# A change to a kernel

A Trainium2 kernel in raw Bass. Each change is traced through the code before it is run; then its result is given, and at the end why.

## The inputs

From the reference program:

~~~python
D_MODEL = 1024
BATCH = 1
SEQ = 256
DEPTH = 2
GRID_W = 64
CTX_LEN = 256
EPS = 1e-6
MLSTM_HEADS = 8
MLSTM_DQK = 64
MLSTM_DV = 64
MLSTM_CONV = 3
MLSTM_CHUNK = 64
DIFF_HEADS = 4
DIFF_DQK = 64
DIFF_DV = 128
ROPE_BASE = 10000.0
Q_BLOCK = 128
CONV_WIDTH = 31
D_FF = 2816
N_EXPERTS = 8
TOP_K = 2
D_FF_EXPERT = 2816
MOE_BLOCK = 128
MQK = MLSTM_HEADS * MLSTM_DQK
MV = MLSTM_HEADS * MLSTM_DV
MG = 4 * MLSTM_HEADS
DQK = DIFF_HEADS * 2 * DIFF_DQK
DVW = DIFF_HEADS * DIFF_DV
OFF_MQ = 0
OFF_MK = OFF_MQ + MQK
OFF_MV = OFF_MK + MQK
OFF_MO = OFF_MV + MV
OFF_MG = OFF_MO + MV
OFF_DQ = OFF_MG + MG
OFF_DK = OFF_DQ + DQK
OFF_DV = OFF_DK + DQK
IN0_WIDTH = OFF_DV + DVW
MIX0_WIDTH = MV + DVW
F32 = jnp.float32
CHUNK = 64
N_MIXERS = 2
MIX_WIDTH = D_MODEL // 2
SGU_CHUNK = 128
SGU_HEADS = 4
SGU_HEAD_DIM = MIX_WIDTH // SGU_HEADS
CONV_WIDTH_2 = 3
N_MEM = 256
XA_HEADS = 4
XA_HEAD_DIM = MIX_WIDTH // XA_HEADS
N_EXPERTS_2 = 16
N_GROUPS = 4
GROUP_SIZE = N_EXPERTS_2 // N_GROUPS
def setup_inputs(seed=0):
    out = dict(first_inputs(seed))
    for name, value in second_inputs(seed + 1).items():
        if name != "x":
            out[name + "_2"] = value
    return out
def setup_inputs(seed=0):
    import zlib
    import numpy as np
    out = dict(_drawn_inputs(seed))
    spreads = {}
    factors = {'sgu_ln_g_2': 5.386, 'sgu_ln_b_2': 15.381, 'sgu_b_2': 8.0}
    for name, (base, spread) in spreads.items():
        noise = np.random.default_rng([zlib.crc32(name.encode()), seed]).standard_normal(out[name].shape)
        drawn = base * np.exp(spread * noise) if base else spread * noise
        out[name] = jnp.asarray(drawn.astype(out[name].dtype))
    for name, factor in factors.items():
        out[name] = (out[name] * factor).astype(out[name].dtype)
    return out
~~~

## The kernel

This version passes the check below. Parts that the changes do not touch are left out, as marked.

~~~python
from contextlib import ExitStack
import numpy as np
import concourse.bass as bass
from concourse import mybir
P = 128
F32 = mybir.dt.float32
ALU = mybir.AluOpType
ACT = mybir.ActivationFunctionType
AX = mybir.AxisListType
D = 1024
KC = D // P
T = 256
TT = T // P
# ... lines 14 to 16 left out
FSTEP = 256
NSTEP = FF // FSTEP
NE1 = 8
NE2 = 16
NG = 4
GS = NE2 // NG
NSTEP2 = (D // 2) // FSTEP
MH, MD = 8, 64
# ... lines 25 to 30 left out
ALPHA = 4 ** 0.25
GR = 40
CAP = 96
LAG = 3
RING = 4
QUAD = 32
NBANK = 4
class Moe:
    def __init__(self, name, bins, experts, halves):
        self.name, self.bins, self.experts, self.halves = name, bins, experts, halves
        self.steps = experts * halves
        self.blocks = bins * self.steps
        self.rounds = self.blocks * 3 // 4
        self.before = {}
    def counts(self):
        n = {name: self.rounds for name in ("upped", "silued", "hidden", "turned_h", "hidden_turned")}
        n |= {name: KC * self.bins // 4 for name in ("gathered", "gather_taken")}
# ... lines 48 to 54 stand in the diff
    def home(self, i, c):
        return divmod(3 * i + c, 4)
    def done_in(self, i):
        return (3 * i + 2) // 4
    def ended(self, r):
        return [i for i in range(self.blocks) if self.done_in(i) == r]
# ... lines 61 to 65 left out
MOE1 = Moe("1", NE1, 1, NSTEP)
MOEA = Moe("A", NG, GS, NSTEP2)
MOEB = Moe("B", NG, GS, NSTEP2)
MOES = (MOE1, MOEA, MOEB)
for _name in MOE1.counts():
    for _i, _m in enumerate(MOES):
        _m.before[_name] = sum(o.counts()[_name] for o in MOES[:_i])
def plan_stream():
# ... lines 74 to 77 left out
    g_at, pos, filled = {}, 0, [0] * RING
# ... lines 79 to 108 left out
GAP5 = ["mod1_10", "mod1_11"]
# ... lines 110 to 114 left out
def lagged(chunks):
    out = []
    for i, f in enumerate(chunks):
        out += [f] + ([f"{chunks[i - 1]}T"] if i else [])
    return out + [f"{chunks[-1]}T"]
def plan_banks():
# ... lines 121 to 126 left out
    names += lagged(GAP1)
    names += [f"wo{n}{t}" for n in range(2) for t in range(TT)] + lagged(GAP2) + lagged(GAP3)
    names += [f"{w}{c}{j}" for c in range(2) for w in ("pa", "pg") for j in range(2)]
# ... lines 130 to 141 stand in the diff
    bank_of = plan_banks()
    with ExitStack() as ctx:
        def sb(name, shape, dt=F32):
            return ctx.enter_context(nc.sbuf_tensor(name, shape, dt))
        sems = {}
        def sem(name):
            if name not in sems:
                sems[name] = ctx.enter_context(nc.semaphore(name))
            return sems[name]
# ... lines 151 to 153 left out
        X = sb("X", [P, TT, D])
        XN = sb("XN", [P, TT, D])
        TOK = sb("TOK", [P, TT, D])
# ... lines 157 to 160 left out
        ident = sb("ident", [P, P])
# ... lines 162 to 170 left out
        T1 = carve(wide, 2 * D, KC, T)
        RS = carve(wide, 4 * D, 4, D)
        pack = T2[:, :, :].rearrange("p k t -> p (k t)")[:, 0:4 * P].rearrange("p (a n) -> p a n", a=4)
        PCOL = sb("PCOL", [P, 4, P])
        CT = sb("CT", [P, KC, 2])
        MODX = sb("MODX", [P, 2, 48])
        MODC = sb("MODC", [P, 16])
        SCL = sb("SCL", [P, 5, KC])
        mskf = sb("mskf", [P, 3, P])
# ... lines 180 to 186 stand in the diff
        chosen = sb("chosen", [P, TT, NE1])
        place = sb("place", [P, TT, NE1 + 1])
        sgt = sb("sgt", [P, NG, 3, GS])
        sgm = sb("sgm", [P, NG, 2])
        bplace = sb("bplace", [P, TT])
        bgates = sb("bgates", [P, TT, GS])
        sgates = sb("sgates", [P, 2, GS])
        flag = sb("flag", [P, 4], mybir.dt.int32)
        SG = sb("SG", [P, 2, FSTEP])
        H = sb("H", [P, 2, FSTEP])
# ... lines 197 to 231 left out
        diags = carve(XNf, 0, NDIAG, P)
        SGC = carve(dreg, 2304, 2, NCH)
# ... lines 234 to 239 stand in the diff
        PTM = carve(T2f, D + 4 * P, 4, P)
        PM2 = carve(T2f, D, 2, P)
        PTM2 = carve(T2f, D + 4 * P, 2, P)
        CBf = CB[:, :, :].rearrange("p k n -> p (k n)")
        CQ = carve(CBf, 0, KC, QUAD)
        quad_rows = CBf[:, KC * QUAD:KC * QUAD + P]
        first_parts = carve(T1[:, :, :].rearrange("p k t -> p (k t)"), 0, 4, NCH)
        parts = (SG[:, :, :].rearrange("p a n -> p (a n)"), CBf[:, KC * QUAD + P:KC * QUAD + P + NCH])
        upper = CBf[:, 0:P]
        ones = CBf[:, P:2 * P]
        slots2 = carve(CBf, 2 * P, 2, P)
        homes = CBf[:, 4 * P:6 * P]
        chunks = carve(CBf, 6 * P, 2, CAP)
# ... lines 253 to 293 left out
        last_output.update(dq="dq1", dk="dkc1", dv="dvc1", gates="fg", mk="mkc1", mq="mq1", mv="mvc1", mo="mo1")
# ... lines 295 to 304 left out
        def spilled(eng, m):
            eng.wait_ge(sem("flag_ready"), 1 + MOES.index(m))
# ... lines 307 to 313 left out
        def second_pass(eng, m, first, steps, tail, end=False):
# ... lines 315 to 318 left out
            with eng.If(spilled(eng, m) > 0):
# ... lines 320 to 327 left out
                if end:
                    eng.wait_ge(sem(f"baton{m.name}"), 1 + 2 * m.bins * baton_bin(m))
        @block.sync
        def _(sp):
# ... lines 332 to 359 left out
            def dense_loads(w1, w3, w2):
                for st in range(NSTEP):
# ... lines 362 to 365 left out
                    else:
                        sp.wait_ge(sem("upped"), TT * (st - RING + 1))
# ... lines 368 to 370 left out
                    if st >= RING:
                        sp.wait_ge(sem("down_done"), TT * (st - RING + 1))
                    sp.dma_start(dring[:, s, :, :], w2[f, :].rearrange("(j p) n -> p j n", p=P)).then_inc(sem(f"down_in{s}"), 16)
                for st in range(NSTEP):
                    holder[st % RING] = ("upped", TT * (st + 1))
            def expert_loads(m, w1, w3, w2, updated):
# ... lines 377 to 380 left out
                def up(i):
# ... lines 382 to 385 left out
                    else:
                        sp.wait_ge(sem("moe_upped"), m.before["upped"] + m.done_in(i - RING) + 1)
# ... lines 388 to 390 left out
                def down(i):
                    s = i % RING
                    e, f = columns(i)
                    if i >= RING:
                        sp.wait_ge(sem("moe_down_done"), m.before["down_done"] + i - RING + 1)
# ... lines 396 to 410 left out
            def second_loads(m, w1, w3, w2):
                with sp.If(spilled(sp, m) > 0):
# ... lines 413 to 424 left out
                    sp.wait_ge(sem(f"baton{m.name}"), 1 + 2 * m.bins * baton_bin(m))
            load("mod0_0")
            sp.dma_start(X[:, :, :], A["x"][0].rearrange("(t p) d -> p t d", p=P)).then_inc(sem("x_loaded"), 16)
            load("mod0_1")
            sp.dma_start(TOK[:, :, :], A["ctx"][0].rearrange("(t p) d -> p t d", p=P)).then_inc(sem("ctx_loaded"), 16)
# ... lines 430 to 447 left out
            sp.dma_start(out[0].rearrange("(t p) d -> p t d", p=P), X[:, :, :]).then_inc(sem("stored"), 16)
            sp.wait_ge(sem("stored"), 16)
        @block.gpsimd
        def _(pool):
            cnt = {}
            def step(ins, name="pool_step"):
# ... lines 454 to 459 stand in the diff
            step(pool.memset(quad_rows, 0.0))
            for g in range(4):
                i = pool.memset(quad_rows[QUAD * g:QUAD * g + 1, :], 1.0)
            step(i, "quads_made")
            step(pool.memset(gbias[:, :], 0.0))
            for d in range(2):
                for w in range(2):
                    pool.dma_start(gbias[32 * d:32 * d + 8, w:w + 1],
                                   A["l0_mlstm_gate_b"][16 * d + 8 * w:16 * d + 8 * w + 8].rearrange("(n a) -> n a", a=1)
                                   ).then_inc(sem("consts_in"), 16)
            for i, n in enumerate(("l0_lambda_q1", "l0_lambda_k1", "l0_lambda_q2", "l0_lambda_k2")):
# ... lines 471 to 477 stand in the diff
            step(pool.memset(onesr, 1.0))
            step(pool.memset(WG[:, :, :, :], 0.0), "gate_pad")
# ... lines 480 to 504 left out
            def rows_after(v, loads):
                pool.wait_ge(sem("x_updated"), v)
                for s, lo, a, n in loads:
                    pool.dma_start(RS[:, s, lo:lo + n], row(a, n)).then_inc(sem("params_in"), 16)
            pool.wait_ge(sem("x_updated"), 1)
            pool.dma_start(TOK[:, :, :], A["mem_2"][0].rearrange("(t p) d -> p t d", p=P)).then_inc(sem("mem_loaded"), 16)
# ... lines 511 to 515 left out
            last = int(GAP5[1][5:])
# ... lines 517 to 519 left out
            wait_output(pool, GAP5[-1] + "T")
            step(pool.memset(CBf[:, 0:2 * P], 1.0))
            step(pool.affine_select(out=upper, in_=upper, compare_op=ALU.is_ge, fill=0.0, base=-1,
# ... lines 523 to 533 stand in the diff
            rows_after(5, [(0, 0, A["ln2_b_2"][0], D), (1, 0, A["ln1_g_2"][1], D), (2, 0, A["ln1_b_2"][1], D)])
            pool.wait_ge(sem("x_updated"), 6)
            step(pool.memset(hT2[:, :, 0:2], 0.0), "margins")
            rows_after(6, [(3, 0, A["ln2_g_2"][1], D), (0, 0, A["ln2_b_2"][1], D)])
        @block.tensor
        def _(pe):
            def bank_for(name):
                b, n = bank_of[name]
                if n:
                    pe.wait_ge(sem(f"bank_read{b}"), n)
                return banks[b]
            def filled(ins, name):
                ins.then_inc(sem(f"bank_ready{bank_of[name][0]}"), 1)
# ... lines 547 to 553 left out
            def operand_chunk(k, fresh):
                if fresh and k % 2 == 0:
                    pe.wait_ge(sem("turned_read"), 4 * (turn[0] - 1) + k // 2 + 1)
# ... lines 557 to 743 left out
            def mlstm_values(h):
# ... lines 745 to 748 left out
                for d in range(2):
                    pe.wait_ge(sem("mlstm_weighted"), 2 * h + d + 1)
                    for t in range(TT):
                        ps = parts[d][t]
                        for n, (s, at) in enumerate(ps):
                            lo = (2 * d + t) * (MD + 1)
# ... lines 755 to 780 left out
            def dense_ffn():
                nu = TT * NSTEP
                for i in range(nu + 2):
                    if i < nu:
                        st, t = divmod(i, TT)
                        s = st % RING
                        if t == 0:
                            pe.wait_ge(sem(f"pair_in{s}"), 32 * (st // RING + 1))
# ... lines 789 to 795 left out
                    if i >= 2:
                        st, t = divmod(i - 2, TT)
                        s = st % RING
                        if t == 0:
                            pe.wait_ge(sem(f"down_in{s}"), 16 * (st // RING + 1))
# ... lines 801 to 805 left out
                        m.then_inc(sem("down_done"), 1)
# ... lines 807 to 814 left out
            def moe(m, src):
                xg = XGS[m.name]
                upto = lambda name, n: pe.wait_ge(sem(f"moe_{name}"), m.before[name] + n)
                half = 4 * CAP
                def gather(n):
                    at, k = divmod(n, KC)
                    o = banks[3] if at else banks[4 + n % 4]
                    if at:
                        upto("gather_taken", n)
                    elif n >= 4:
                        upto("gather_taken", n - 3)
                    for t in range(TT):
                        if m is MOE1:
# ... lines 828 to 833 stand in the diff
                    for b in range(m.bins):
                        for r in range(3):
                            at = 2 * CAP * b + 32 * r
                            for t in range(TT):
                                i = pe.matmul(banks[2][:, (3 * b + r) * GS:(3 * b + r + 1) * GS],
                                              PMG[:, t * 2 * half + at:t * 2 * half + at + P], gates[:, t, b * GS:(b + 1) * GS],
                                              start=t == 0, stop=t == 1)
                    i.then_inc(sem("moe_slot_gated"), 1)
                def up(r):
                    for i in sorted({i for i, _ in m.pieces(r)}):
                        pe.wait_ge(sem(f"moe_up_in{i % RING}"), m.before["up_in"] + 32 * (i // RING + 1))
# ... lines 845 to 866 left out
                def down(i):
                    b, q = divmod(i, m.steps)
                    first, last = q == 0, q == m.steps - 1
                    pe.wait_ge(sem(f"moe_down_in{i % RING}"), m.before["down_in"] + 16 * (i // RING + 1))
# ... lines 871 to 873 left out
                    def part(c, h, j, g):
# ... lines 875 to 887 left out
                    part(2, 0, 1, 3).then_inc(sem("moe_down_done"), 1)
                def turn_places(b):
# ... lines 890 to 894 left out
                    for h in range(2):
                        for t in range(TT):
                            i = pe.transpose(banks[3][:, (2 * h + t) * P:(2 * h + t + 1) * P], PMS[:, t, h * P:(h + 1) * P], ident[:, :])
                    i.then_inc(sem("moe_places_turned"), 1)
                def scatter(b, p, o):
                    t, h = divmod(p, 2)
                    upto("places_taken", b + 1)
                    upto("ys_ready", b + 1)
                    if o is banks[3] and 4 * b + p:
# ... lines 904 to 910 stand in the diff
                    slot_gates()
                final = m.bins - 1
# ... lines 913 to 964 left out
            def banks_read_before(name):
                i = list(bank_of).index(name)
                for b in range(NBANK):
                    pe.wait_ge(sem(f"bank_read{b}"), len([q for q in range(i) if q % NBANK == b]))
# ... lines 969 to 1012 left out
                    tok_unit(f"pw2{n}{t}", T2, t, w, fresh=n == t == 0)
            mod_jobs(GAP5)
# ... lines 1015 to 1041 stand in the diff
            pe.wait_ge(sem("x_updated"), 4)
            turn_job(X)
            for n in range(2):
                w = chunk_in(f"za{n}")
                for t in range(TT):
                    tok_unit(f"za{n}{t}", T1, t, w, fresh=n == t == 0)
# ... lines 1048 to 1095 left out
            for b in range(2):
                o = bank_for(f"tokT{b}")
                for j in range(2):
                    for t in range(TT):
                        c = 2 * b + j
                        m = pe.transpose(o[:, j * T + t * P:j * T + (t + 1) * P], TOK[:, t, c * P:(c + 1) * P], ident[:, :])
                filled(m, f"tokT{b}")
            pe.wait_ge(sem("cat_ready"), 1)
            for n in range(2):
                w = chunk_in(f"woA{n}")
                for t in range(TT):
# ... lines 1107 to 1113 stand in the diff
            pe.wait_ge(sem("x_updated"), 6)
            turn_job(X)
            for n in range(4):
                w = chunk_in(f"zb{n}")
                for j in range(2):
                    feat_unit(f"zb{n}{j}", T1, j, w, fresh=n == j == 0)
            memory_attention(1, XH)
            pe.wait_ge(sem("cat_ready"), 2)
            for n in range(2):
                w = chunk_in(f"woB{n}")
                for t in range(TT):
# ... lines 1125 to 1131 stand in the diff
            moe(MOEB, X)
        @block.scalar
        def _(act):
            cnt = {}
            def step(ins, name="act_step"):
                cnt[name] = cnt.get(name, 0) + 1
                ins.then_inc(sem(name), 1)
                act.wait_ge(sem(name), cnt[name])
            def take(name):
                b, n = bank_of[name]
                act.wait_ge(sem(f"bank_ready{b}"), n + 1)
                return banks[b]
            def freed(ins, name):
                ins.then_inc(sem(f"bank_read{bank_of[name][0]}"), 1)
# ... lines 1146 to 1150 left out
            def operand(dst, scl=None, shf=None, ready=True):
# ... lines 1152 to 1163 left out
                act.wait_ge(sem("turned_read"), cnt["turned_read"])
# ... lines 1165 to 1177 left out
            def mod_parts(name):
# ... lines 1179 to 1184 left out
                act.wait_ge(sem(f"bank_read{bank_of[name][0]}"), bank_of[name][1] + 1)
                act.activation(sm[:, 500:501], sm[:, 500:501], ACT.Copy).then_inc(sem("parts_taken"), 1)
# ... lines 1187 to 1194 left out
            act.wait_ge(sem("consts_in"), 16 * 14)
# ... lines 1196 to 1198 left out
            act.wait_ge(sem(f"bank_read{bank_of['ig'][0]}"), bank_of["ig"][1] + 1)
# ... lines 1200 to 1202 left out
            act.wait_ge(sem(f"bank_read{bank_of['fg'][0]}"), bank_of["fg"][1] + 1)
# ... lines 1204 to 1206 left out
            for i, n in enumerate(("mk0", "mk1", "mkc0", "mkc1", "mq0", "mq1")):
# ... lines 1208 to 1210 left out
                if n[1] == "k":
                    lo = 0 if "c" in n else T
# ... lines 1213 to 1233 left out
            for u in range(2 * DH):
# ... lines 1235 to 1241 left out
                if u >= 1:
# ... lines 1243 to 1245 left out
                    act.activation(PT[:, (u - 1) % 2, :], banks[6][:, :], ACT.Copy).then_inc(sem("diff_prob_turned"), 1)
# ... lines 1247 to 1249 left out
            act.activation(PT[:, 1, :], banks[6][:, :], ACT.Copy).then_inc(sem("diff_prob_turned"), 1)
# ... lines 1251 to 1274 left out
            def evict_tok(name, n, t):
                o = take(f"{name}{n}{t}")
                act.activation(XN[:, t, n * NCH:(n + 1) * NCH], o[:, :], ACT.Copy).then_inc(
                    sem(f"bank_read{bank_of[f'{name}{n}{t}'][0]}"), 1)
# ... lines 1279 to 1294 left out
            def take_turned(i, g, bank):
                act.wait_ge(sem("turned_h"), g + 1)
                if not (isinstance(g, int) and g < 2):
                    act.wait_ge(sem("down_done"), g - 1)
                act.activation(HT[:, i % 2, :, :], bank[:, 0:2 * P].rearrange("p (j n) -> p j n", j=2),
                               ACT.Copy).then_inc(sem("hidden_turned"), 1)
# ... lines 1301 to 1305 left out
            act.wait_ge(sem("down_done"), U_FFN)
            for t in range(TT):
                for n in range(2):
                    act.activation(XN[:, t, n * NCH:(n + 1) * NCH], banks[4 + 2 * t + n][:, :], ACT.Copy).then_inc(
                        sem("sums_taken"), 1)
            act.wait_ge(sem("sums_taken"), 2 * TT)
            act.activation(sm[:, 500:501], sm[:, 500:501], ACT.Copy).then_inc(sem("ys_ready"), 1)
            for f in GAP3:
                mod_parts(f)
            def moe(m, scl=None, shf=None):
                xg = XGS[m.name]
                upto = lambda name, n: act.wait_ge(sem(f"moe_{name}"), m.before[name] + n)
                half = 4 * CAP
# ... lines 1319 to 1341 left out
                def take_round(r):
# ... lines 1343 to 1345 left out
                    act.activation(HQ[:, r % 4, :, :], banks[2][:, 2 * P * (r % 2):2 * P * (r % 2 + 1)].rearrange("p (j n) -> p j n", j=2),
                                   ACT.Copy).then_inc(sem("moe_hidden_turned"), 1)
                def take_bin(b):
# ... lines 1349 to 1351 left out
                    act.activation(PTM[:, :, :], banks[3][:, :].rearrange("p (a n) -> p a n", a=4), ACT.Copy).then_inc(
# ... lines 1353 to 1369 left out
                def take(b, r):
                    act.activation(sgates[:, 0, 0:m.experts], banks[3][:, 2 * P:2 * P + m.experts], ACT.Copy)
                    act.activation(PTM2[:, :, :], banks[3][:, 0:2 * P].rearrange("p (t n) -> p t n", t=TT), ACT.Copy)
                    rows(XG2, banks[0], 0)
                    return rows(XG2, banks[1], 1)
# ... lines 1375 to 1409 left out
            for u in range(2):
# ... lines 1411 to 1414 left out
                act.wait_ge(sem(f"bank_read{bank_of[f'taps{u}'][0]}"), bank_of[f"taps{u}"][1] + 1)
                act.activation(sm[:, 500:501], sm[:, 500:501], ACT.Copy).then_inc(sem("chunk_convolved"), 1)
# ... lines 1417 to 1425 left out
            for b in range(4):
                act.wait_ge(sem("turned"), 4 * turn[0] + b + 1)
                act.activation(XN[:, b % 2, (b // 2) * NCH:(b // 2 + 1) * NCH], banks[4 + b][:, :], ACT.Copy).then_inc(
# ... lines 1429 to 1441 left out
            for f in GAP5:
                mod_parts(f)
# ... lines 1444 to 1450 stand in the diff
            step(m, "router_act")
            moe(MOE1, SCL[:, 4, :], MODX[:, 1, 24:32])
            root()
            operand(T1)
            for n in range(2):
                for t in range(TT):
                    o = take(f"za{n}{t}")
# ... lines 1458 to 1464 left out
            def memory_attention(units):
                for h in range(XH + 1):
# ... lines 1467 to 1475 left out
                    if h:
# ... lines 1477 to 1479 left out
                        act.activation(PMT[:, (h - 1) % 2, :, :], banks[6][:, :].rearrange("p (c t) -> p c t", c=2),
                                       ACT.Copy).then_inc(sem("mem_prob_turned"), 1)
# ... lines 1482 to 1487 left out
                copy_feat(f"tokT{b}", T2[:, 2 * b:2 * b + 2, :])
            step(act.activation(sm[:, 500:501], sm[:, 500:501], ACT.Copy), "cat_ready")
# ... lines 1490 to 1495 stand in the diff
                moe(MOEA if l == 0 else MOEB)
                root()
                if l == 0:
                    operand(T1)
# ... lines 1500 to 1511 left out
        def _(dve):
            cnt = {}
            def step(ins, name="dve_step"):
                cnt[name] = cnt.get(name, 0) + 1
                ins.then_inc(sem(name), 1)
                dve.wait_ge(sem(name), cnt[name])
            def take(name):
                b, n = bank_of[name]
                dve.wait_ge(sem(f"bank_ready{b}"), n + 1)
                return banks[b]
            def free(ins, name):
                b, n = bank_of[name]
                ins.then_inc(sem(f"bank_read{b}"), 1)
                dve.wait_ge(sem(f"bank_read{b}"), n + 1)
# ... lines 1526 to 1531 left out
            junk = sm[:, 124:125]
# ... lines 1533 to 1550 left out
            def layer_norm(src, dst, g, b, eps, width, pieces=True):
                nb = width // NCH
# ... lines 1553 to 1629 left out
            dve.wait_ge(sem("consts_in"), 16 * 14)
# ... lines 1631 to 1651 left out
            dve.wait_ge(sem(f"chunk_in{s}"), 16 * (g_at["gates"][1] + 1))
# ... lines 1653 to 1699 left out
            for i in range(2):
                m = dve.reduce_sum(sm[:, 40 + i:41 + i], lamv[:, 2 * i, :], axis=AX.X)
            step(m, "lambdas")
            dve.wait_ge(sem("lambda_exp"), 1)
            step(dve.tensor_tensor(sm[:, 42:43], sm[:, 40:41], sm[:, 41:42], ALU.subtract))
# ... lines 1705 to 1710 stand in the diff
                                    ident[0:GR, 32 * d:32 * d + MH].rearrange("p (h a) -> p h a", a=1).broadcast_to([GR, MH, P]))
            step(m)
            step(dve.memset(junk, 0.0), "gate_cols")
# ... lines 1714 to 1744 left out
            dve.wait_ge(sem(f"bank_read{bank_of['mo1'][0]}"), bank_of["mo1"][1] + 1)
            step(dve.memset(junk, 0.0), "mlstm_operands")
            for h in range(MH):
                dve.wait_ge(sem("mlstm_scored"), h + 1)
                for d, msk in enumerate((mskf, mskb)):
                    at = 32 * d + h
                    lo = d * T
# ... lines 1752 to 1819 left out
            for n in range(2):
                for t in range(TT):
                    b, k = bank_of[f"wo{n}{t}"]
                    dve.wait_ge(sem(f"bank_read{b}"), k + 1)
# ... lines 1824 to 1830 left out
            for i in range(U_FFN):
# ... lines 1832 to 1834 left out
                dve.tensor_tensor(H[:, i % 2, :], SG[:, i % 2, :], banks[i % 2][:, FSTEP:NCH], ALU.mult).then_inc(sem("hidden"), 1)
# ... lines 1836 to 1847 left out
            for c in range(2):
                for j in range(2):
                    b, k = bank_of[f"pg{c}{j}"]
                    dve.wait_ge(sem(f"bank_read{b}"), k + 1)
# ... lines 1852 to 1897 left out
            def ranks(dst, v):
                g, n = v.shape[1], v.shape[2]
                a = v.rearrange("p g (a j) -> p g a j", a=1).broadcast_to([P, g, n, n])
                b = v.rearrange("p g (e a) -> p g e a", a=1).broadcast_to([P, g, n, n])
                s0 = rk[:, 0, 0:g * n * n].rearrange("p (g e j) -> p g e j", g=g, e=n)
                s1 = rk[:, 1, 0:g * n * n].rearrange("p (g e j) -> p g e j", g=g, e=n)
                dve.tensor_tensor(s0, a, b, ALU.is_gt)
                step(dve.tensor_tensor(s1, a, b, ALU.is_equal))
                tri = tri8[:, 0:n, 0:n].rearrange("p (a e) j -> p a e j", a=1).broadcast_to([P, g, n, n])
# ... lines 1907 to 1951 stand in the diff
                                    ).then_inc(sem("moe_slot_gates_taken"), 1)
                    upto("slot_gates_taken", 1)
                    for x in range(2):
                        i = dve.tensor_copy(sgm[64 * x:64 * x + 64, :, :], sgt[64 * x:64 * x + 64, :, 1, x::2])
                    i.then_inc(sem("moe_mixed_gates"), 1)
                    upto("mixed_gates", 1)
# ... lines 1958 to 2014 left out
                def add_tokens(b, r):
                    for g in range(4):
                        t, w = divmod(g, 2)
                        v = TOK[:, t, w * NCH:(w + 1) * NCH]
                        i = dve.tensor_tensor(v, banks[g][:, :], v, ALU.add)
                    return i
                upto("added", 4 * m.bins)
                dve.memset(junk, 0.0).then_inc(sem(f"baton{m.name}"), 1)
                second_pass(dve, m, [(0, pick_bin), (1, one_hot)], [(2, product), (6, add_down)], [(1, add_tokens)], end=True)
            sort_tokens(MOE1, R1)
            moe(MOE1)
            post(1, TOK)
            dve.wait_ge(sem("gelu_done"), 1)
            def memory_attention(units):
                def bias(h):
# ... lines 2030 to 2032 left out
                    step(dve.reduce_max(sm[:, 44:46], banks[4 + h % 2][:, :].rearrange("p (t m) -> p t m", t=TT), axis=AX.X))
# ... lines 2034 to 2047 left out
            dve.wait_ge(sem(f"bank_read{b}"), k + 1)
# ... lines 2049 to 2069 left out
            def group_router(name):
                b, k = bank_of[f"rt{name}"]
                dve.wait_ge(sem(f"bank_read{b}"), k + 1)
# ... lines 2073 to 2075 left out
                gr = sm[:, 280:288].rearrange("p (t g) -> p t g", t=TT)
                for t in range(TT):
                    m = dve.tensor_tensor(sel[:, t, :], gates[:, t, 0:NE2], rbias[:, :], ALU.add)
                step(m)
                ranks(sm[:, 240:272].rearrange("p (g e) -> p g e", e=GS), sm[:, 208:240].rearrange("p (g e) -> p g e", e=GS))
                step(dve.tensor_scalar(sm[:, 240:272], sm[:, 240:272], 2.0, None, ALU.is_lt))
                step(dve.tensor_tensor(sel, sel, m2, ALU.mult))
# ... lines 2083 to 2088 stand in the diff
                step(dve.reduce_sum(sm[:, 62:64], gates[:, :, 0:NE2], axis=AX.X))
                step(dve.reciprocal(sm[:, 62:64], sm[:, 62:64]))
                for t in range(TT):
                    m = dve.tensor_scalar(gates[:, t, 0:NE2], gates[:, t, 0:NE2], sm[:, 62 + t:63 + t], None, ALU.mult)
# ... lines 2093 to 2102 stand in the diff
                if l == 0:
                    dve.wait_ge(sem("margins"), 3)
                    dve.wait_ge(sem("conv_gates"), 1)
                    for j in range(2):
                        o = take(f"zb2{j}")
                        free(dve.tensor_tensor(hT2[:, 2 * j:2 * j + 2, 2:T + 2], cgT[:, 2 * j:2 * j + 2, :],
# ... lines 2109 to 2118 left out
                    dve.memset(junk, 0.0).then_inc(sem("cat_ready"), 1)
def rope_table():
    width, axis = 64, 32
# ... lines 2122 to 2128 left out
        for pos in (r, c):
            a = f(pos[:, None] * inv).astype(np.float32)
            cols += [sign * a, a]
        parts.append(np.concatenate(cols, axis=1))
    return np.stack(parts, axis=1).astype(np.float32)
# ... lines 2134 to 2147 left out
~~~

## The check

Each version is built for the chip and then run in the instruction-level simulator with its race detector on. The run must end, and the outputs must be finite and agree with the reference within bounds. A version can fail by a data race, a semaphore race, a deadlock, NaN or inf, wrong values, a read of memory that it has not written, or a refusal by the build. The simulator fills memory that was never written with NaN and refuses most reads of bytes that still belong to an earlier tile.

## Change 1, to the kernel above

~~~diff
--- before.py
+++ after.py
@@ -48,7 +48,7 @@
         n |= {name: self.bins for name in ("places_turned", "places_taken", "ys_ready", "slots_placed")}
         n |= {name: 4 * self.bins for name in ("scattered", "added")}
         n |= {name: int(self.experts > 1) for name in ("slot_gated", "slot_gates_taken", "mixed_gates")}
-        n |= {"all_placed": 1, "down_done": self.blocks, "up_in": 32 * self.blocks // RING, "down_in": 16 * self.blocks // RING}
+        n |= {"all_placed": TT, "down_done": self.blocks, "up_in": 32 * self.blocks // RING, "down_in": 16 * self.blocks // RING}
         return n
     def pieces(self, r):
         return [divmod(4 * r + g, 3) for g in range(4)]
@@ -130,12 +130,12 @@
     names += lagged(LATE) + ["taps0", "taps1"]
     names += ["kv0k0", "kv0k1", "kv0v0", "kv0v1", "kv1k0", "kv1k1"]
     names += lagged(GAP4) + ["kv1v0"] + [f"pw2{n}{t}" for n in range(2) for t in range(TT)]
-    names += lagged(GAP5) + ["kv1v1", "rt1", "pos1"]
+    names += lagged(GAP5) + ["kv1v1", "part1", "rt1", "pos1", "cnt1"]
     names += [f"za{n}{j}" for n in range(3) for j in range(2)] + ["sguT"]
     names += [f"sg{t}" for t in range(TT)] + ["tokT0", "tokT1"]
-    names += [f"woA{n}{t}" for n in range(2) for t in range(TT)] + ["rtA", "posA"]
+    names += [f"woA{n}{t}" for n in range(2) for t in range(TT)] + ["partA", "rtA", "posA", "cntA"]
     names += [f"zb{n}{j}" for n in range(4) for j in range(2)]
-    names += [f"woB{n}{t}" for n in range(2) for t in range(TT)] + ["rtB", "posB"]
+    names += [f"woB{n}{t}" for n in range(2) for t in range(TT)] + ["partB", "rtB", "posB", "cntB"]
     return {n: (i % NBANK, i // NBANK) for i, n in enumerate(names)}
 def two_blocks(nc, A, out):
     g_at = plan_stream()
@@ -180,7 +180,8 @@
         mskb = sb("mskb", [P, 3, P])
         sm = sb("sm", [P, 512])
         gbias = sb("gbias", [GR, 2])
-        wrt = sb("wrt", [P, KC, NE1 + NE2])
+        wrt = sb("wrt", [P, KC, QUAD])
+        quad_sum = sb("quad_sum", [P, QUAD])
         rbias = sb("rbias", [P, NE2])
         tri8 = sb("tri8", [P, NE1, NE1])
         gates = sb("gates", [P, TT, NE2 + GS])
@@ -234,6 +235,7 @@
         XGS = {"1": carve(wide, 2 * D, KC, NE1 * CAP), "A": carve(wide, D, KC, NG * CAP), "B": carve(wide, D, KC, NG * CAP)}
         XG2 = carve(wide, 2 * D, KC, P)
         PMG = arena[:, 4096:4096 + 1536]
+        router_parts = H[:, 0, :]
         HQ = carve(RB[:, :, :].rearrange("p a n -> p (a n)"), 0, 4, 2, P)
         YS = carve(T2f, 0, D)
         PMS = carve(T2f, D, 2, 2 * P)
@@ -454,6 +456,7 @@
                 cnt[name] = cnt.get(name, 0) + 1
                 ins.then_inc(sem(name), 1)
                 pool.wait_ge(sem(name), cnt[name])
+            step(pool.memset(wrt[:, :, NE1 + NE2:], 0.0))
             step(pool.memset(ident[:, :], 0.0))
             step(pool.affine_select(out=ident[:, :], in_=ident[:, :], compare_op=ALU.not_equal, fill=1.0, base=0,
                                     pattern=[[-1, P]], channel_multiplier=1), "ident_made")
@@ -471,7 +474,7 @@
                 pool.dma_start(lamv[:, i, :], row(A[n], DQ)).then_inc(sem("consts_in"), 16)
             pool.dma_start(rope[:, :, :, :], A["rope"].rearrange("(t p) a n -> p t a n", p=P)).then_inc(sem("consts_in"), 16)
             pool.dma_start(wrt[:, :, 0:NE1], A["l1_router_w"].rearrange("(k p) n -> p k n", p=P)).then_inc(sem("consts_in"), 16)
-            pool.dma_start(wrt[:, :, NE1:], A["router_w_2"].rearrange("(k p) n -> p k n", p=P)).then_inc(sem("consts_in"), 16)
+            pool.dma_start(wrt[:, :, NE1:NE1 + NE2], A["router_w_2"].rearrange("(k p) n -> p k n", p=P)).then_inc(sem("consts_in"), 16)
             pool.dma_start(rbias[:, :], row(A["router_b_2"], NE2)).then_inc(sem("consts_in"), 16)
             pool.dma_start(RS[:, 0, 0:NCH], row(A["l0_mlstm_norm_g"], NCH)).then_inc(sem("consts_in"), 16)
             pool.dma_start(RS[:, 0, NCH:D], row(A["l0_diff_norm_g"], NCH)).then_inc(sem("consts_in"), 16)
@@ -523,11 +526,11 @@
                                     pattern=[[1, P]], channel_multiplier=-1))
             iota = lambda dst, base, *pattern: pool.iota(dst, pattern=[list(q) for q in pattern], base=base, channel_multiplier=0,
                                                          allow_small_or_imprecise_dtypes=True)
-            iota(slots2, CAP, (P, 2), (1, P))
-            iota(chunks, 0, (0, 2), (1, CAP))
-            iota(homes[:, 0:64], 0, (1, 64))
-            iota(homes[:, 64:192].rearrange("p (a n) -> p a n", a=4), 64, (0, 4), (1, 32))
-            step(iota(homes[:, 192:256], 0, (1, 64)), "slots_made")
+            iota(slots2, 1 + CAP, (P, 2), (1, P))
+            iota(chunks, 1, (0, 2), (1, CAP))
+            iota(homes[:, 0:64], 1, (1, 64))
+            iota(homes[:, 64:192].rearrange("p (a n) -> p a n", a=4), 65, (0, 4), (1, 32))
+            step(iota(homes[:, 192:256], 1, (1, 64)), "slots_made")
             rows_after(4, [(0, 0, A["sgu_ln_g_2"][0], NCH), (0, NCH, A["sgu_ln_b_2"][0], NCH),
                            (1, 0, A["ln1_g_2"][0], D), (2, 0, A["ln1_b_2"][0], D), (3, 0, A["ln2_g_2"][0], D)])
             pool.dma_start(sguw, A["sgu_w_2"][0].rearrange("h i j -> i h j")).then_inc(sem("sgu_in"), 16)
@@ -828,6 +831,8 @@
                             rhs = PMG[:, t * 2 * half + at * half:t * 2 * half + (at + 1) * half]
                         else:
                             rhs = PMG[:, t * 2 * half:(t + 1) * 2 * half].rearrange("p (b n) -> p b n", b=NG)[:, :, 0:CAP]
+                        if n == 0:
+                            upto("all_placed", t + 1)
                         i = pe.matmul(o[:, 0:half], src[:, t, k * P:(k + 1) * P], rhs, start=t == 0, stop=t == 1)
                     i.then_inc(sem("moe_gathered"), 1)
                 def slot_gates():
@@ -904,7 +909,6 @@
                         upto("added", 4 * b + p if b < m.bins - 1 else 4 * b)
                     pe.matmul(o[:, :], PTM[:, 2 * h + t, :], YS[:, h * NCH:(h + 1) * NCH], start=True, stop=True).then_inc(
                         sem("moe_scattered"), 1)
-                upto("all_placed", 1)
                 for n in range(KC):
                     gather(n)
                 if m is not MOE1:
@@ -1015,27 +1019,34 @@
             tok_unit("kv1v1", memT, 1, w_kv)
             pe.wait_ge(sem("normed"), 6)
             turn_job(XN)
-            def router(name, lo, n):
-                o = bank_for(name)
+            def router(m, lo, n):
+                b, q = bank_of[f"part{m.name}"]
+                o = bank_for(f"part{m.name}")
+                for r in range(2):
+                    for g in range(4):
+                        k = 4 * r + g
+                        operand_chunk(k, True)
+                        i = pe.matmul(o[QUAD * g:QUAD * (g + 1), 0:T], wrt[:, k, :], T1[:, k, :], start=r == 0, stop=r == 1)
+                filled(i, f"part{m.name}")
+                o = bank_for(f"rt{m.name}")
+                pe.wait_ge(sem(f"bank_read{b}"), q + 1)
+                pe.wait_ge(sem("quad_sum_made"), 1)
                 for t in range(TT):
-                    for k in range(KC):
-                        operand_chunk(k, t == 0)
-                        m = pe.matmul(o[:, t * n:(t + 1) * n], T1[:, k, t * P:(t + 1) * P], wrt[:, k, lo:lo + n],
-                                      start=k == 0, stop=k == KC - 1)
-                filled(m, name)
+                    i = pe.matmul(o[:, t * n:(t + 1) * n], router_parts[:, t * P:(t + 1) * P], quad_sum[:, lo:lo + n], start=True, stop=True)
+                filled(i, f"rt{m.name}")
             def places(m):
-                name, nb = f"pos{m.name}", m.bins
-                o = bank_for(name)
+                nb = m.bins
+                o = bank_for(f"pos{m.name}")
                 pe.wait_ge(sem("bins_chosen"), 1 + MOES.index(m))
                 pe.wait_ge(sem("slots_made"), 1)
                 v = chosen[:, :, 0:nb]
-                pe.matmul(o[:, 0:nb], upper, v[:, 0, :], start=True, stop=True)
-                pe.matmul(o[:, nb:2 * nb], upper, v[:, 1, :], start=True, stop=False)
-                pe.matmul(o[:, nb:2 * nb], ones, v[:, 0, :], start=False, stop=True)
+                pe.matmul(o[:, 0:2 * nb].rearrange("p (t b) -> p t b", t=TT), upper, v, start=True, stop=False)
+                filled(pe.matmul(o[:, nb:2 * nb], ones, v[:, 0, :], start=False, stop=True), f"pos{m.name}")
+                o = bank_for(f"cnt{m.name}")
                 for t in range(TT):
-                    i = pe.matmul(o[:, 2 * nb:3 * nb], ones, v[:, t, :], start=t == 0, stop=t == 1)
-                filled(i, name)
-            router("rt1", 0, NE1)
+                    i = pe.matmul(o[:, 0:nb], ones, v[:, t, :], start=t == 0, stop=t == 1)
+                filled(i, f"cnt{m.name}")
+            router(MOE1, 0, NE1)
             places(MOE1)
             banks_read_before("za00")
             moe(MOE1, XN)
@@ -1107,7 +1118,7 @@
                     tok_unit(f"woA{n}{t}", T2, t, w)
             pe.wait_ge(sem("x_updated"), 5)
             turn_job(X)
-            router("rtA", NE1, NE2)
+            router(MOEA, NE1, NE2)
             places(MOEA)
             banks_read_before("zb00")
             moe(MOEA, X)
@@ -1125,7 +1136,7 @@
                     tok_unit(f"woB{n}{t}", T2, t, w)
             pe.wait_ge(sem("x_updated"), 7)
             turn_job(X)
-            router("rtB", NE1, NE2)
+            router(MOEB, NE1, NE2)
             places(MOEB)
             for b in range(NBANK):
                 pe.wait_ge(sem(f"bank_read{b}"), len([1 for v in bank_of.values() if v[0] == b]))
@@ -1444,7 +1455,11 @@
             root()
             root()
             copy_values(1, 1)
+            def take_router(m):
+                o = take(f"part{m.name}")
+                freed(act.activation(router_parts, o[:, 0:T], ACT.Copy), f"part{m.name}")
             operand(T1, SCL[:, 4, :], MODX[:, 1, 24:32])
+            take_router(MOE1)
             act.wait_ge(sem("router_max"), 1)
             for t in range(TT):
                 m = act.activation(gates[:, t, 0:NE1], gates[:, t, 0:NE1], ACT.Exp, bias=sm[:, 60 + t:61 + t])
@@ -1490,6 +1505,7 @@
             root()
             operand(T1)
             for l, name in ((0, "A"), (1, "B")):
+                take_router(MOEA if l == 0 else MOEB)
                 o = take(f"rt{name}")
                 m = act.activation(gates[:, :, 0:NE2], o[:, 0:TT * NE2].rearrange("p (t e) -> p t e", t=TT), ACT.Sigmoid)
                 freed(m, f"rt{name}")
@@ -1705,6 +1721,9 @@
             step(dve.tensor_scalar(sm[:, 43:44], sm[:, 42:43], LAM_INIT, -1.0, ALU.add, ALU.mult))
             o = take("gT")
             free(dve.tensor_copy(GCt[:, :, :], o[:, 0:6 * GR].rearrange("p (a n) -> p a n", a=6)), "gT")
+            step(dve.tensor_tensor(quad_sum[:, :], ident[:, 0:QUAD], ident[:, QUAD:2 * QUAD], ALU.add))
+            step(dve.tensor_tensor(quad_sum[:, :], quad_sum[:, :], ident[:, 2 * QUAD:3 * QUAD], ALU.add))
+            step(dve.tensor_tensor(quad_sum[:, :], quad_sum[:, :], ident[:, 3 * QUAD:4 * QUAD], ALU.add), "quad_sum_made")
             wait_output(dve, "mo1")
             for d in range(2):
                 m = dve.tensor_copy(SEL[0:GR, d * MH:(d + 1) * MH, :],
@@ -1907,45 +1926,51 @@
                 step(dve.tensor_tensor(s1, s1, tri, ALU.mult))
                 step(dve.tensor_tensor(s0, s0, s1, ALU.add))
                 step(dve.tensor_reduce(dst, s0, axis=AX.X, op=ALU.add))
-            dve.memset(TOK[:, :, :], 0.0)
             for f in GAP5:
                 mod_job(f)
             o = take("rt1")
             free(dve.tensor_copy(gates[:, :, 0:NE1], o[:, 0:TT * NE1].rearrange("p (t e) -> p t e", t=TT)), "rt1")
             R1 = sm[:, 208:224].rearrange("p (t e) -> p t e", t=TT)
             ranks(R1, gates[:, :, 0:NE1])
+            def choose(m, mask):
+                step(dve.tensor_copy(chosen[:, :, 0:m.bins], mask), "bins_chosen")
+            def sort_tokens(m, mask):
+                nb = m.bins
+                o = take(f"pos{m.name}")
+                v = place[:, :, 0:nb]
+                m_ = dve.scalar_tensor_tensor(v, o[:, 0:2 * nb].rearrange("p (t b) -> p t b", t=TT), 1.0, mask, ALU.add, ALU.mult)
+                free(m_, f"pos{m.name}")
+                b, q = bank_of[f"pos{m.name}"]
+                dve.wait_ge(sem(f"bank_read{b}"), q + 1)
+                half = 4 * CAP
+                wide_chunks = chunks[:, 0, :] if m is MOE1 else chunks[:, :, :].rearrange("p a n -> p (a n)")
+                n = 2 * half // m.bins
+                for t in range(TT):
+                    dve.tensor_tensor(PMG[:, t * 2 * half:(t + 1) * 2 * half].rearrange("p (b n) -> p b n", b=m.bins),
+                                      wide_chunks.rearrange("p (a n) -> p a n", a=1).broadcast_to([P, m.bins, n]),
+                                      place[:, t, 0:m.bins].rearrange("p (b a) -> p b a", a=1).broadcast_to([P, m.bins, n]),
+                                      ALU.is_equal).then_inc(sem("moe_all_placed"), 1)
+                    if t == 0:
+                        o = take(f"cnt{m.name}")
+                        step(dve.reduce_max(sm[:, 300:301], o[:, 0:nb], axis=AX.X))
+                        free(dve.memset(junk, 0.0), f"cnt{m.name}")
+                i = MOES.index(m)
+                step(dve.tensor_scalar(flag[:, i:i + 1], sm[:, 300:301], float(CAP), None, ALU.is_gt), "flag_ready")
             step(dve.tensor_scalar(sm[:, 208:224], sm[:, 208:224], 2.0, None, ALU.is_lt))
+            choose(MOE1, R1)
             step(dve.reduce_max(sm[:, 62:64], gates[:, :, 0:NE1], axis=AX.X))
             step(dve.tensor_scalar(sm[:, 60:62], sm[:, 62:64], -1.0, None, ALU.mult), "router_max")
+            sort_tokens(MOE1, R1)
+            dve.memset(TOK[:, :, :], 0.0)
             dve.wait_ge(sem("router_act"), 1)
             step(dve.tensor_tensor(gates[:, :, 0:NE1], gates[:, :, 0:NE1], R1, ALU.mult))
             step(dve.reduce_sum(sm[:, 62:64], gates[:, :, 0:NE1], axis=AX.X))
             step(dve.reciprocal(sm[:, 62:64], sm[:, 62:64]))
             for t in range(TT):
-                m = dve.tensor_scalar(gates[:, t, 0:NE1], gates[:, t, 0:NE1], sm[:, 62 + t:63 + t], None, ALU.mult)
-            step(m)
-            def sort_tokens(m, mask):
-                nb = m.bins
-                step(dve.tensor_copy(chosen[:, :, 0:nb], mask), "bins_chosen")
-                o = take(f"pos{m.name}")
-                v = place[:, :, 0:nb]
-                step(dve.scalar_tensor_tensor(v, o[:, 0:2 * nb].rearrange("p (t b) -> p t b", t=TT), 1.0, mask, ALU.add, ALU.mult))
-                step(dve.tensor_scalar(v, v, -1.0, None, ALU.add))
-                step(dve.reduce_max(sm[:, 300:301], o[:, 2 * nb:3 * nb], axis=AX.X))
-                free(dve.memset(junk, 0.0), f"pos{m.name}")
-                i = MOES.index(m)
-                step(dve.tensor_scalar(flag[:, i:i + 1], sm[:, 300:301], float(CAP), None, ALU.is_gt), "flag_ready")
+                i = dve.tensor_scalar(gates[:, t, 0:NE1], gates[:, t, 0:NE1], sm[:, 62 + t:63 + t], None, ALU.mult)
+            step(i)
             def moe(m):
                 upto = lambda name, n: dve.wait_ge(sem(f"moe_{name}"), m.before[name] + n)
-                half = 4 * CAP
-                wide_chunks = chunks[:, 0, :] if m is MOE1 else chunks[:, :, :].rearrange("p a n -> p (a n)")
-                n = 2 * half // m.bins
-                for t in range(TT):
-                    i = dve.tensor_tensor(PMG[:, t * 2 * half:(t + 1) * 2 * half].rearrange("p (b n) -> p b n", b=m.bins),
-                                          wide_chunks.rearrange("p (a n) -> p a n", a=1).broadcast_to([P, m.bins, n]),
-                                          place[:, t, 0:m.bins].rearrange("p (b a) -> p b a", a=1).broadcast_to([P, m.bins, n]),
-                                          ALU.is_equal)
-                i.then_inc(sem("moe_all_placed"), 1)
                 if m is not MOE1:
                     upto("slot_gated", 1)
                     dve.tensor_copy(sgt[:, :, :, :], banks[2][:, 0:3 * NG * GS].rearrange("p (b r e) -> p b r e", b=NG, r=3)
@@ -2083,6 +2108,7 @@
                 step(dve.tensor_reduce(sm[:, 272:280], sm[:, 208:240].rearrange("p (g e) -> p g e", e=GS), axis=AX.X, op=ALU.add))
                 ranks(gr, gs)
                 step(dve.tensor_scalar(sm[:, 280:288], sm[:, 280:288], 1.0, None, ALU.is_lt))
+                choose(MOEA if name == "A" else MOEB, gr)
                 step(dve.tensor_tensor(sm[:, 240:272].rearrange("p (g e) -> p g e", e=GS), sm[:, 240:272].rearrange("p (g e) -> p g e", e=GS),
                                        sm[:, 280:288].rearrange("p (g a) -> p g a", a=1).broadcast_to([P, 2 * NG, GS]), ALU.mult))
                 step(dve.tensor_tensor(gates[:, :, 0:NE2], gates[:, :, 0:NE2], m2, ALU.mult))
@@ -2093,10 +2119,10 @@
                 step(m)
             for l, name in ((0, "A"), (1, "B")):
                 projected(name, 8 if l == 0 else 11)
-                dve.tensor_scalar(TOK[:, :, :], X[:, :, :], ALPHA, None, ALU.mult)
                 group_router(name)
                 m = MOEA if l == 0 else MOEB
                 sort_tokens(m, sm[:, 280:288].rearrange("p (t g) -> p t g", t=TT))
+                dve.tensor_scalar(TOK[:, :, :], X[:, :, :], ALPHA, None, ALU.mult)
                 moe(m)
                 dve.wait_ge(sem("params_in"), 16 * (11 if l == 0 else 13))
                 step(layer_norm(TOK, X, RS[:, 3, :], RS[:, 0, :], LN_EPS, D), "x_updated")
~~~

### Trace

1. The hunks in diff order.
- `counts`: `all_placed` goes from 1 to `TT` = 2.
- `plan_banks`: adds `part*` and `cnt*` before and after each `rt*`/`pos*` pair.
- Buffers: `wrt` widens from 24 to 32 columns, `quad_sum` [P,32] is new, and `router_parts` aliases `H[:, 0, :]`.
- Pool: zeroes `wrt[:, :, 24:]`, narrows a DMA to columns 8:24, and bases the iotas one higher.
- PE gather: waits on `all_placed` per t inside n == 0, and the wait before the loop goes.
- PE `router` and `places` are rewritten, and the calls pass Moe objects.
- ACT: `take_router` is called for 1, A and B.
- DVE: builds `quad_sum`, `choose` is split out, `sort_tokens` also writes PMG, and the writes of TOK move later.

2. Router arithmetic. For g = 0, r = 0, k is 0: `wrt[:, 0, :]` is K=128, M=32, and T1 is the moving operand with N=256. It writes partitions 0:32. For g = 3, r = 1, k is 7 and the output is partitions 96:128. Row 32g+c holds column c summed over chunks g and g+4.
`quad_sum[p, j]` adds the four 32-column slices of ident, so it is 1 exactly where p mod 32 equals j. The second matmul has stationary [128,128] and moving [128,n]. It gives token × expert with columns lo:lo+n, which are 0:8 or 8:24. All eight chunks are summed once. The values match the old product apart from rounding order.

3. Do the four interleaved groups in one bank spoil each other's accumulation? The Trainium skill's PSUM page states that on trn2 a starting matmul clears written-bits over bank × the quadrants it writes. Groups 0..3 sit in four different quadrants, so start at g = 1 leaves g = 0 alone. The r = 1 matmuls accumulate where r = 0 set the bits. Starts 0, 32, 64 and 96 are legal column tiles. Each 256-column fp32 output is 1 KiB, within a bank.

4. Are wrt columns 24:32 written before PE reads them? `step(pool.memset(wrt[:, :, NE1 + NE2:], 0.0))` waits for itself before pool issues the constant DMAs. ACT and DVE wait for `consts_in` at 16*14, a count that is unchanged, and PE reads wrt only after `turned_read` from ACT. The columns loaded are 0:8 and 8:24, which with 24:32 cover everything.

5. `quad_sum`. Each of the three additions goes through `step`, so the in-place chain waits. The third increments `quad_sum_made`, incremented nowhere else in the print, and PE waits for 1. Ident is already used on this engine directly afterwards for SEL, and `take("gT")` waits for PE work ahead of it.

6. Bank rotation around MOE1. The tail is mod1_10, mod1_11, mod1_10T, mod1_11T, kv1v1, part1, rt1, pos1, cnt1. The predecessors four back are mod1_11 for part1, mod1_10T for rt1, mod1_11T for pos1, and kv1v1 for cnt1.
- DVE runs its GAP5 mod jobs before `take("rt1")`, and ACT runs `copy_values(1, 1)` before its operand. All of those are released without needing part1.
- ACT: operand, take part1, copy, release.
- PE: the rt matmul waits `bank_read{b}` at q+1.
- DVE: rt1, ranks, `bins_chosen`. PE: pos, then cnt. DVE: pos, PMG t=0, cnt.

No cycle appears. For A the predecessors are woA00, woA01, woA10 and woA11, and B is alike; they are read before X is updated. The direct use of banks 0..3 by moe is guarded by `banks_read_before("za00")`, which counts cnt1 as well, and for B by the full count over `bank_of`.

7. `router_parts` over H. PE's earlier reads of H, transposing hidden pieces, are consumed by ACT itself through `turned_h` or its moe counterpart before ACT reaches `take_router`. After the copy, PE reads H[:,0] in the rt matmul. DVE next writes H in moe only after up matmuls, which PE issues later, and the skill's TensorE page says matmuls complete in program order. The PE wait on part's `bank_read` orders ACT's write before the read. Uses of H in the left-out lines cannot be checked.

8. `places`. The first matmul takes v as [P, 2, nb] into columns 0:2nb with start. The second adds ones·v0 onto nb:2nb without start. The bits of those columns are set by the first, so t=1 gets its prefix plus the total of t=0. Columns 0:nb never receive stop=True. The PSUM page says the last flag has no effect, so the data is complete; whether the simulator objects is not stated. The increment is on the second matmul, which completes last. `cnt` sums both token tiles into 0:nb, as the old third region did.

9. Offset of places. Formerly (o+1)*mask−1 faced slots from 0; now (o+1)*mask faces slots from 1. Tokens not chosen hold 0, which no slot equals.
- First slot: rank 0 gives 1, and chunks start at 1.
- Last slot: rank 95 gives 96, the last of chunks.
- Overflow: rank 96 gives 97, and `slots2` starts at 1+CAP = 97.
- Homes: 1..64, then four times 65..96, then 1..64.

All three tables move together. The second pass's picker lies in left-out lines, so its use of `place` is taken through the table only.

10. PMG and `all_placed`. For MOE1, n = 768/8 = 96, against chunks[:,0,:] of 96; for A, n = 192, against 2·96. Inside `sort_tokens`, `free` waits for its own increment, so `place` has landed before the comparison. DVE increments 1 then 2; before is 0, 2, 4 for the three Moes. PE at n = 0 waits before+1, then before+2, each ahead of its matmul. n ≥ 1 follows both. The single producer makes each count unambiguous.

11. Does the earlier signal expose anything it used to cover? For A and B, `group_router` finishes normalising gates before `sort_tokens`, so PE's `slot_gates` still reads finished gates. For MOE1 normalisation now follows the signal. `slot_gates` is skipped there, so no printed PE or ACT access reads gates after Exp. For MOE1, ACT touches gates only between `router_max` and `router_act`, and the moved sort does not write gates.
PMG's earlier write in arena still follows pos, hence PE's router and ACT's whole operand. XG written over T1 follows `moe_gathered`, hence all the part matmuls.

12. TOK. For MOE1 the memset now comes after the sort and before the steps that finish gates; additions are DVE's own, much later. For A and B, X·ALPHA comes after the sort, while PE only reads X. The next waited DVE instruction in moe, `slot_gates_taken`, follows it in the engine's strict FIFO, well before `add_tokens`. The token transposes that read TOK were finished before X was updated.

13. Masks. `choose(MOE1, R1)` comes after the is_lt step; `choose` in `group_router` takes gr right after its is_lt step, and sm[280:288] is not rewritten in the printed lines. chosen is reused only after PE's earlier count was taken. cnt's reader: `reduce_max` is stepped, then `free`, then flag is computed and incremented once per Moe, matching `1 + MOES.index(m)`.

14. Space and names. wrt grows 256 bytes and quad_sum 128 bytes per partition; the total cannot be formed. `choose` and `sort_tokens` are defined before use, and H before its alias.

15. Weighing. No printed line yields a race, a cycle or a wrong value. The riskiest new access is ACT's write into H[:,0] read by PE, closed by `pe.wait_ge(sem(f"bank_read{b}"), q + 1)`. What remains is hidden users of H, `place` or gates, and the open stop flag on pos. The forecast is that the version will pass.

Verdict before the run: it passes the check (chance of passing: 80 in 100).

### Result

The version failed with a data race.

~~~text
RaceCondition: Single-core race (core 0)
READ(place) without proper synchronization with prior op WRITE(place) which is DVE instruction #682, but this READ is only synchronized with DVE instructions through #681.
Prior Instruction I-15269 : DVE TensorScalarPtr wait:S[bank_ready1]>=27 out=[dt.float32@place_set:[[18, 128], [9, 2], [1, 8]]] in=[dt.float32@bank1_set:[[512, 128], [1, 16]], 1, dt.float32@sm_set+208:[[512, 128], [1, 16]]] op0=AluOpType.add reverse0=False op1=AluOpType.mult reverse1=False apply_transpose=False is_tensor_scalar_addr=False is_scalar_tensor_tensor=True is_tensor_tensor_scan=False negate_second_output=False  update:S[bank_read1]++1
Current Instruction I-15272 : DVE TensorTensor wait:S[bank_read1]>=27 out=[dt.float32@arena_set+4096:[[5664, 128], [1, 768]]] in=[dt.float32@CB_set+768:[[1024, 128], [0, 8], [1, 96]], dt.float32@place_set:[[18, 128], [1, 8], [0, 96]]] op=AluOpType.is_equal  update:S[moe_all_placed]++1
~~~

## Trying a fix

For `MOE1`, DVE #682 writes `place` and raises `bank_read1`; I-15272, the `PMG` comparison for t = 0, reads `place` after only `bank_read1 >= 27`. By the message, that READ is only synchronized with DVE instructions through #681, so it contradicts step 10. The change put `free(m_, ...)` where `step` had covered the write. `bank_read1` is shared by all readers of bank 1, whereas `dve_step` belongs to DVE. By the printed numbering, 27 should include `pos1`; the count's failure to cover #682 likely rests on releases in left-out lines. The repair tried here gives `place` its own completion wait, then releases the bank on a later instruction. Repeating the `bank_read1` wait adds nothing. `cnt` already uses `step` before `free`, so it needs no edit.

~~~diff
--- before.py
+++ after.py
@@ -1939,8 +1939,6 @@
                 o = take(f"pos{m.name}")
                 v = place[:, :, 0:nb]
-                m_ = dve.scalar_tensor_tensor(v, o[:, 0:2 * nb].rearrange("p (t b) -> p t b", t=TT), 1.0, mask, ALU.add, ALU.mult)
-                free(m_, f"pos{m.name}")
-                b, q = bank_of[f"pos{m.name}"]
-                dve.wait_ge(sem(f"bank_read{b}"), q + 1)
+                step(dve.scalar_tensor_tensor(v, o[:, 0:2 * nb].rearrange("p (t b) -> p t b", t=TT), 1.0, mask, ALU.add, ALU.mult))
+                free(dve.memset(junk, 0.0), f"pos{m.name}")
                 half = 4 * CAP
                 wide_chunks = chunks[:, 0, :] if m is MOE1 else chunks[:, :, :].rearrange("p a n -> p (a n)")
~~~

`step` makes DVE wait for the write of `place` on `dve_step`, and the following memset releases the position bank once, as before the change. The first comparison then has an ordering that does not depend on `bank_read1`, for all three Moes. No memory or bank count changes. The remaining risk is a second fault hidden so far: the earlier `PMG` signal, the `router_parts` hand-over through a bank count, or whatever makes `bank_read1` insufficient. Chance of passing: 72 in 100.

The patched version failed with a data race.

~~~text
RaceCondition: Single-core race (core 0)
WRITE(arena) without proper synchronization with prior op READ(arena) which is PE instruction #1627, but this WRITE is only synchronized with PE instructions through #1618.
Prior Instruction I-3549 :  PE Matmult wait:S[moe_gather_taken]>=1 out=[dt.float32@bank4_set:[[512, 128], [1, 384]]] in=[dt.float32@arena_set+4096:[[5664, 128], [1, 384]], dt.float32@XN_set+512:[[2048, 128], [1, 128]]] start_tensor_calc=True stop_tensor_calc=False tile_size=(128, 128) tile_position=(0, 0) 
Current Instruction I-15274 : DVE TensorTensor wait:S[bank_read1]>=27 out=[dt.float32@arena_set+4096:[[5664, 128], [1, 768]]] in=[dt.float32@CB_set+768:[[1024, 128], [0, 8], [1, 96]], dt.float32@place_set:[[18, 128], [1, 8], [0, 96]]] op=AluOpType.is_equal  update:S[moe_all_placed]++1
~~~

### A second try, on top of the first

The first cause was wrong: its patch mended a symptom, and the same fault shows further on. PE #1627 is already the n = 4, t = 0 gather of `MOE1`, which must follow `moe_all_placed` 1 and 2, yet I-15274 writes `PMG` for t = 0. It is a second sort. The change adds `sort_tokens(MOE1, R1)` before the TOK memset, while the old call before `moe(MOE1)` remains. That call finds `bank_ready1` and `bank_read1` already at 27, so no wait covers its own work or PE's reads. Hence the race on `place`, then this one on arena, ordered only through PE #1618. It also repeats the releases, `moe_all_placed` and `flag_ready`. Each Moe must be sorted once. The late call must go, since the early one is the change's purpose.

~~~diff
--- before.py
+++ after.py
@@ -2045,5 +2045,4 @@
                 dve.memset(junk, 0.0).then_inc(sem(f"baton{m.name}"), 1)
                 second_pass(dve, m, [(0, pick_bin), (1, one_hot)], [(2, product), (6, add_down)], [(1, add_tokens)], end=True)
-            sort_tokens(MOE1, R1)
             moe(MOE1)
             post(1, TOK)
~~~

With one sort, `PMG` and `place` of `MOE1` are written once before the gather, and `bank_read1`, the count bank, `moe_all_placed` and `flag_ready` advance by the amounts that later waits expect. The `step` from the first patch stays and is harmless. MOEA and MOEB have one call each. The run had already passed the router, the first sort and early gathers. Later parts, the shared `H` buffer and the second pass over shifted slots remain untested. Chance of passing: 85 in 100.

The patched version passed the check.

The run confirms that removing the late `sort_tokens(MOE1, R1)` ends the race; the patched version was not run on a chip. This cures the fault and gives up nothing of the change, since the early sort stays. The `step` from the first patch is stronger than a single call needs, and the removal was not run without it.

The first try guessed at left-out lines, although the second call is printed. Its "releases the position bank once" holds for one call only: over both calls `MOE1` released it twice. In the second try, "no wait covers its own work" is too wide, since `step` already covered `place`.

## Why change 1 failed

The deciding rule, from the messages and the code, is that a wait whose value was reached earlier does not order the work done since. Before the change, one call under `step`, with a `dve_step` count of its own, protected `place`.

A chip is likely harmed too. MOEA's waits for 3 and 4 would already be met, so PE may gather early (not run).

The trace in hindsight. No step visited the old `sort_tokens(MOE1, R1)` above `moe(MOE1)`. It is printed in the kernel and is removed by no hunk.

Step 10 assumed a single call: "DVE increments 1 then 2; before is 0, 2, 4". Real increments are 4 for MOE1 against a planned `TT` = 2. Its claim that `free` "waits for its own increment" fails in the second call for MOE1.

Step 13's "incremented once per Moe" is also false, since `flag_ready` rises twice for MOE1, so MOEA's wait for 2 is met early. Step 12's order of sort, then TOK memset, describes only the first call. Step 11 overlooks that the second sort rewrites `PMG` after PE has been released to gather; the first try's run showed that race.

Step 6 counted one release each of `pos1` and `cnt1`, where there are two. Its statement that moe's direct use of banks 0..3 is guarded is false as well, since the first call's releases already let PE past `banks_read_before("za00")` while the second call still reads banks 1 and 2. Step 7's hand-over of `router_parts` through part's `bank_read` fails for MOEA and MOEB: `partA` and `partB` lie in bank 2 like `cnt1`, whose extra release leaves the count one ahead, so PE's wait can be met before ACT's copy (not run). Step 15's "No printed line yields a race" is false for the same missed call.

Listing the calls of `sort_tokens` would have shown the duplicate, whose bank waits are already met. Steps 2, 3 and 9 match the code.

To carry over. When a change moves a call earlier, look for the old call in the unchanged lines and count every increment over all calls. A helper that waits for a fixed count from a plan finds that count already reached on its second call, so the wait does not order what that call does.
